# A change to a kernel

A Trainium2 kernel in raw Bass. Each change is traced through the code before it is run; then its result is given, and at the end why.

## The inputs

From the reference program:

~~~python
D_MODEL = 1024
BATCH = 1
SEQ = 512
DEPTH = 2
MIX_WIDTH = D_MODEL
ATTN_WIDTH = MIX_WIDTH // 2
POOL_WIDTH = MIX_WIDTH - ATTN_WIDTH
HEAD_DIM = 64
N_HEADS = ATTN_WIDTH // HEAD_DIM
N_KV_HEADS = 2
GROUP = N_HEADS // N_KV_HEADS
KV_WIDTH = N_KV_HEADS * HEAD_DIM
WINDOW = 128
BLOCK = 128
ROT_DIM = HEAD_DIM // 4
ROPE_THETA = 500000.0
POOL_WINDOWS = (2, 4, 8, 16)
N_POOL_GROUPS = len(POOL_WINDOWS)
POOL_GROUP_WIDTH = POOL_WIDTH // N_POOL_GROUPS
IN_WIDTH = ATTN_WIDTH + 2 * KV_WIDTH + POOL_WIDTH
D_FF = ((int(np.ceil(8 * D_MODEL / 3)) + 255) // 256) * 256
N_MOD = 6
EPS = 1e-6
NEG_INF = -1e30
DEPTH_2 = 1
HG_HEADS = 8
HG_DK = 128
HG_DV = D_MODEL // HG_HEADS
HG_DIM_K = HG_HEADS * HG_DK
HG_DIM_V = HG_HEADS * HG_DV
RET_HEADS = 4
RET_DK = 256
RET_DV = 256
RET_DIM_K = RET_HEADS * RET_DK
RET_DIM_V = RET_HEADS * RET_DV
ROPE_BASE = 10000.0
MAX_POS_OFFSET = 4096
CHUNK = 64
N_GROUPS = 4
EXPERTS_PER_GROUP = 8
N_EXPERTS = N_GROUPS * EXPERTS_PER_GROUP
def setup_inputs(seed=0):
    out = dict(first_inputs(seed))
    for name, value in second_inputs(seed + 1).items():
        if name != "x":
            out[name + "_2"] = value
    return out
def setup_inputs(seed=0):
    import zlib
    import numpy as np
    out = dict(_drawn_inputs(seed))
    spreads = {}
    factors = {'sinks': 2.987, 'b_group_2': 4.411, 'b_router_2': 2.768}
    for name, (base, spread) in spreads.items():
        noise = np.random.default_rng([zlib.crc32(name.encode()), seed]).standard_normal(out[name].shape)
        drawn = base * np.exp(spread * noise) if base else spread * noise
        out[name] = __import__('jax').numpy.asarray(drawn.astype(out[name].dtype))
    for name, factor in factors.items():
        out[name] = (out[name] * factor).astype(out[name].dtype)
    return out
~~~

## The kernel

This version passes the check below. Parts that the changes do not touch are left out, as marked.

~~~python
from contextlib import ExitStack
import concourse.bass as bass
import concourse.mybir as mybir
import numpy as np
from concourse.alu_op_type import AluOpType as ALU
F32 = mybir.dt.float32
I32 = mybir.dt.int32
F32R = mybir.dt.float32r
ACT = mybir.ActivationFunctionType
AXX = mybir.AxisListType.X
P = 128
D = 1024
KD = D // P
S = 512
T = S // P
# ... lines 16 to 42 left out
def layer_units():
    units = [("mod", 0, j) for j in range(MOD_PARTS)]
    for l in range(LAYERS):
        units += [("in", l, j) for j in range(IN_UNITS)]
        for g, (_, at) in enumerate(MOD_GROUPS):
# ... lines 48 to 71 left out
LAST_BLOCK = {q: j for j, (q, _) in enumerate(BLOCKS)}
# ... lines 73 to 104 left out
        self.eng, self.sem, self.n = eng, sem, 0
# ... lines 106 to 111 left out
def shape_constants():
    c = {}
    c["one_row"] = np.zeros((P, 4, P), np.float32)
    for j in range(4):
        c["one_row"][32 * j, j] = 1.0
    c["one_row"] = c["one_row"].reshape(P, -1)
    c["ident"] = np.eye(P, dtype=np.float32)
# ... lines 119 to 158 left out
def build(nc, A, K, out, stop=None):
    with ExitStack() as ctx:
        sems = {}
        def sem(name):
            if name not in sems:
                sems[name] = ctx.enter_context(nc.semaphore(name))
            return sems[name]
# ... lines 166 to 169 left out
        def view(memory, at, shape):
            names = "abcd"[:len(shape)]
            return memory[:, at:at + int(np.prod(shape))].rearrange(
                f"p ({' '.join(names)}) -> p {' '.join(names)}", **dict(zip(names[1:], shape[1:])))
        split_parts = {}
        def view_r(at, shape):
            n = int(np.prod(shape))
            if (at, n) not in split_parts:
                split_parts[at, n] = nc.alloc_sbuf_tensor_at(f"split_{at}_{n}", [P, n], F32R, offset=arena_at + 4 * at)
            return view(split_parts[at, n], 0, shape)
        def take(*shape):
            at = top[0]
            top[0] += int(np.prod(shape))
            assert top[0] <= arena_size, top[0]
            return view(arena, at, shape)
# ... lines 185 to 187 left out
        def take_split(*shape):
            at = align()
            take(2, *shape)
            return view_r(at, (2, *shape))
        psum = ctx.enter_context(nc.psum_tensor("psum", [P, 8, 512], F32))
        def bank(b):
            return psum[:, b, :]
        ring = [take(SLOT) for _ in range(RING)]
# ... lines 196 to 200 left out
        ident = take(P)
# ... lines 202 to 210 left out
        one_row = take(4, P)
# ... lines 212 to 214 left out
        rt = [take(T, ROT_HALF) for _ in range(3)]
# ... lines 216 to 220 left out
        ssq_pre, ssq_post, var, rstd_pre, rstd_post = (take(T) for _ in range(5))
        negm, den, esink, rsum = (take(2, HEADS) for _ in range(4))
# ... lines 223 to 292 left out
        xf_q, xf_k, xb_q, xb_k = (take(4, P) for _ in range(4))
# ... lines 294 to 320 left out
        ln_g, ln_b = ln_gb[:, :, 0], ln_gb[:, :, 1]
# ... lines 322 to 327 left out
        before = take(P)
# ... lines 329 to 336 left out
        cnt, extra, ends, base_e, over_e = (take(EXPERTS) for _ in range(5))
        steps = take(7)
        key_bias, key, place, blocks_e, wide_e, limit_e = (take(EXPERTS) for _ in range(6))
# ... lines 340 to 342 left out
        r4 = [take(T) for _ in range(6)]
# ... lines 344 to 418 left out
        def x_done(l, which, i):
            return T * (2 * l + which) + i + 1
# ... lines 421 to 427 left out
        def _(sp):
            sp.dma_start(ccol, A["c"].rearrange("b (p k) -> p (b k)", p=P)).then_inc(sem("c_in"), 16)
            sp.dma_start(ident, K["ident"]).then_inc(sem("ident_in"), 16)
# ... lines 431 to 481 left out
            for i in range(T):
                sp.wait_ge(sem("x_ready"), x_done(LAYERS - 1, 1, i))
# ... lines 484 to 563 left out
        def mlp_raw(l, p):
            if p < GU_PIECES:
                n, c = UNIT_AT["gu", l, p // 4], p % 4
            else:
                j = max(j for j, (k0, _) in enumerate(DOWN_UNITS) if k0 <= p - GU_PIECES)
# ... lines 569 to 571 left out
        def _(pool):
# ... lines 573 to 575 left out
            for dst, src in ((inv1, K["inv1"]),
                             (pos_i.bitcast(I32), A["positions"].rearrange("b (t p) -> p (b t)", p=P)),
                             (mod_vec.rearrange("p l w a k -> p (l w a k)"), K["mod_vec"]),
                             (one_row.rearrange("p a b -> p (a b)"), K["one_row"]),
# ... lines 580 to 622 left out
            pool.wait_ge(sem("x_ready"), x_done(LAYERS - 1, 1, T - 1))
# ... lines 624 to 639 left out
            for dst, name in ((ln_g[:, 0], "ln1_g_2"), (ln_b[:, 0], "ln1_b_2")):
# ... lines 641 to 648 left out
            for dst, name in ((ln_g[:, 1], "ln2_g_2"), (ln_b[:, 1], "ln2_b_2")):
                pool.dma_start(dst, A[name][0].partition_broadcast(P)).then_inc(sem("ln1_in"), 16)
# ... lines 651 to 689 left out
            C.link(g.tensor_tensor(rank_at, rank_at, rank, ALU.add))
            C.settle()
            for k in range(2):
                g.tensor_tensor(at_k[:, T * k:T * k + T], m_k[:, k], rank_at, ALU.mult).then_inc(sem("routing_pool"), 1)
            pool.wait_ge(sem("routing_dve"), AT)
            for n in range(2 * T):
                g.tensor_scalar(at_onehot[:, n], iota[:, 0:CAP], slot_at[:, n:n + 1], None, ALU.is_equal
                                ).then_inc(sem("routing_pool"), 1)
            for j in range(STATIC):
                if j + 2 <= STATIC:
                    if j + 2 == FIXED:
                        pool.wait_ge(sem("routing_dve"), X_LIST)
                    pool.wait_ge(sem("xs_mm"), j + 1)
                    gather_rows(at(x_list, j + 2), j % 2)
                if j == 0:
                    pool.wait_ge(sem("routing_dve"), Y_LIST)
                pool.wait_ge(sem("y_taken"), j + 1)
                scatter_rows(at(y_list, j), j % 2)
            pool.wait_ge(sem("routing_dve"), TABLE)
            turns = pool.value_load(table_i[0:1, TAB_TURNS:TAB_TURNS + 1].bitcast(I32), min_val=1, max_val=MAX_EXTRA)
            with pool.Fori(0, turns) as i:
                pool.wait_ge(sem("xs_mm"), i + (STATIC + 1))
                pool.sem_inc(sem("store_order"), 1)
                g.tensor_copy(x_now, x_list[:, bass.ds(i + (STATIC + 1), 1)]).then_inc(sem("entry_ready"), 1)
                pool.wait_ge(sem(f"y{LOOP_PAR}_stored"), i * 16 + 16 * LOOP_USES)
                pool.sem_inc(sem("store_order"), 1)
                g.tensor_copy(y_now, y_list[:, bass.ds(i + STATIC, 1)]).then_inc(sem("entry_ready"), 1)
                pool.wait_ge(sem("entry_ready"), i * 2 + 2)
                pool.sem_inc(sem("store_order"), 1)
                gather_rows(x_now, LOOP_PAR)
                pool.wait_ge(sem("y_taken"), i + (STATIC + 1))
                pool.sem_inc(sem("store_order"), 1)
                scatter_rows(y_now, LOOP_PAR)
            pool.wait_ge(sem(f"xrow{LOOP_PAR}_in"), turns * 16 + 16 * (LOOP_USES + 1))
            pool.sem_inc(sem("store_order"), 1)
            def last_root(i):
                pool.wait_ge(sem("tail_act"), SQUARED[i])
                C.link(g.tensor_scalar(lnv[:, i:i + 1], ssq2[:, i:i + 1], 1.0 / D, LN_EPS, ALU.mult, ALU.add))
                C.settle()
                C.link(g.tensor_tensor(rstd[:, i:i + 1], lnv[:, i:i + 1], half, ALU.pow))
                C.settle()
                g.tensor_tensor(shift2[:, i:i + 1], minus_mean[:, i:i + 1], rstd[:, i:i + 1], ALU.mult).then_inc(sem("ln_rstd"), 1)
            def last_bias(i):
                pool.wait_ge(sem("tail_dve"), SCALED[i])
                g.tensor_tensor(x[:, i], x[:, i], ln_b[:, 1], ALU.add).then_inc(sem("x2_pool"), 1)
            last_root(0)
            last_root(1)
            last_bias(0)
            last_root(2)
            last_bias(1)
            last_root(3)
        @block.tensor
        def _(pe):
            def need(kind, l, j):
                n = UNIT_AT[kind, l, j]
                pe.wait_ge(ready[n % RING], loaded_at[n])
                return ring[n % RING]
            def product(out, stationary, moving, start, stop):
                for n, (a, b) in enumerate(((0, 0), (0, 1), (1, 0))):
                    m = nc.tensor.matmul(out, stationary(a), moving(b), start=start and n == 0, stop=stop and n == 2)
                    yield m
            def modulation(g, j):
                b = 7 if g == 0 else 1
                w = need("mod", g, j).rearrange("p (k n) -> p k n", k=2)
                if j == 0 and g:
                    pe.wait_ge(sem("mod_taken"), g)
                for a in range(2):
                    k = 2 * j + a
                    for c in range(4):
                        m = nc.tensor.matmul(psum[32 * c:32 * c + 32, b], crep[:, k], w[:, a, 512 * c:512 * c + 512],
                                             start=k == 0, stop=k == KD - 1)
                m.then_inc(sem("mod_mm"), 1)
            def mod_columns(g, b):
                pe.wait_ge(sem("mod_taken"), g + 1)
                for r in range(4):
                    m = nc.tensor.transpose(psum[:, b, r * P:(r + 1) * P], mod_row[:, MOD_GROUPS[g][0], r * P:(r + 1) * P], ident)
                m.then_inc(sem("modT_mm"), 1)
            def to_features(n, i, b):
                pe.wait_ge(sem("h_row"), T * n + i + 1)
                for k in range(KD):
# ... lines 770 to 775 stand in the diff
            def x_to_features(i):
                pe.wait_ge(sem("x_ready"), x_done(LAYERS - 1, 1, i))
                for k in range(KD):
                    m = nc.tensor.transpose(psum[:, 2 * i + k // 4, (k % 4) * P:(k % 4 + 1) * P],
                                            x[:, i, k * P:(k + 1) * P], ident)
                m.then_inc(sem("xT_mm"), 1)
            pe.wait_ge(sem("dve_consts"), 1)
            modulation(0, 0)
            pe.wait_ge(sem("ident_in"), 16)
            for i in range(T - 1):
                to_features(0, i, 2 * i)
            for j in range(1, MOD_PARTS):
                modulation(0, j)
            mod_columns(0, 6)
            pe.wait_ge(sem("col_ready"), 1)
            for l in range(LAYERS):
                def project(c, i):
                    w = IN_WIDTHS[c]
                    for k in range(KD):
                        if i == 0 and k % 2 == 0:
                            pe.wait_ge(sem("in_lo"), IN_PIECES * l + 4 * c + k // 2 + 1)
                        _, hi, lo = in_piece(l, c, k // 2)
                        for m in product(psum[:, 2 * i + c % 2, 0:w], lambda h: mix_part(h, k)[:, i * P:(i + 1) * P],
                                         lambda h: (hi, lo)[h][:, k % 2], k == 0, k == KD - 1):
                            pass
                        if i == T - 1 and k in (1, 3, 5):
                            m.then_inc(sem("in_taken"), 1)
                    m.then_inc(sem("proj_mm"), 1)
                for i in range(T):
                    if l and i + 1 < T:
                        pe.wait_ge(sem("x_ready"), x_done(l - 1, 1, i + 1))
                        to_features(2 * l, i + 1, 2 * i + 2)
                    elif l == 0 and i == 1:
                        to_features(2 * l, T - 1, 2 * T - 2)
                    features_ready(2 * l, i)
                    project(0, i)
                for c in range(1, IN_UNITS):
                    for i in range(T):
                        if c >= 2:
                            pe.wait_ge(sem("proj_free"), IN_TILES * l + T * (c - 2) + i + 1)
                        project(c, i)
                pe.wait_ge(sem("proj_free"), IN_TILES * (l + 1))
                pe.wait_ge(sem("layer_in"), 64 * l + 64)
                def pool_window(g):
                    for i in range(T):
                        u_i = [proj[:, j, QKV + g * P:QKV + (g + 1) * P] for j in (i, max(i - 1, 0))]
                        o = psum[:, 2 + g % 2, i * P:(i + 1) * P]
                        m = nc.tensor.matmul(o, u_i[0], poolm[:, g, 0 if i else 2], start=True, stop=i == 0)
                        if i:
                            m = nc.tensor.matmul(o, u_i[1], poolm[:, g, 1], start=False, stop=True)
                    m.then_inc(sem("pool_mm"), 1)
                def pool_weights(g):
                    pe.wait_ge(sem("pooled_ready"), 4 * l + (g + 1))
                    if g >= 2:
                        pe.wait_ge(sem("poolT_ready"), 4 * l + (g - 1))
                    nc.tensor.matmul(bank(6 + g % 2), poolw[:, g], pooled[:, g % 2], start=True, stop=True
                                     ).then_inc(sem("poolw_mm"), 1)
                pool_window(0)
                pool_window(1)
                for g in range(POOL_G):
                    pool_weights(g)
                    if g + 2 < POOL_G:
                        pool_window(g + 2)
                pe.wait_ge(sem("rope_done"), l + 1)
                for c in range(6):
                    if c >= 4:
                        pe.wait_ge(sem("qkT_ready"), 6 * l + (c - 3))
                    for i in range(T):
                        src = proj[:, i, c * P:(c + 1) * P] if c < 4 else \
                            kdup[:, i, c - 4].rearrange("p a d -> p (a d)")
                        m = nc.tensor.transpose(psum[:, 2 + c % 4, i * P:(i + 1) * P], src, ident)
                    m.then_inc(sem("qkT_mm"), 1)
                pe.wait_ge(sem("qkT_ready"), 6 * l + 6)
                pe.wait_ge(sem("poolT_ready"), 4 * l + 4)
                def scores(n):
                    k0, nk = (n - 1, 2 * P) if n else (0, P)
                    for jj in range(KVH):
                        if n:
                            pe.wait_ge(sem("score_free"), 16 * l + (4 * (n - 1) + 2 * jj + 2))
                        for j in (2 * jj, 2 * jj + 1):
                            for a in range(2):
                                half = slice(64 * a, 64 * a + 64)
                                m = nc.tensor.matmul(psum[:, 4 + 2 * jj + a, (j % 2) * nk:(j % 2 + 1) * nk],
                                                     qkT[half, j, n * P:(n + 1) * P],
                                                     qkT[half, 4 + jj, k0 * P:k0 * P + nk], start=True, stop=True)
                                if j % 2:
                                    m.then_inc(sem("score_mm"), 1)
                def attend(n):
                    nk = 2 if n else 1
                    pe.wait_ge(sem("probs_ready"), 4 * l + (n + 1))
                    for g in range(4):
                        if 4 * n + g >= 2:
                            pe.wait_ge(sem("probsT_ready"), 16 * l + (4 * n + g - 1))
                        for a in range(2):
                            for b in range(nk):
                                m = nc.tensor.transpose(psum[:, 2 + g % 2, (a * nk + b) * P:(a * nk + b + 1) * P],
                                                        probs[:, n % 2, 2 * g + a, b * P:(b + 1) * P], ident)
                        m.then_inc(sem("probsT_mm"), 1)
                    pe.wait_ge(sem("probsT_ready"), 16 * l + (4 * n + 4))
                    if n:
                        pe.wait_ge(sem("attnT_ready"), 4 * l + n)
                    for h in range(HEADS):
                        v0 = HEADS * HD + KVH * HD + (h // GROUP) * HD
                        o = psum[64 * (h % 2):64 * (h % 2) + 64, 0, (h // 2) * P:(h // 2 + 1) * P]
                        for b in range(nk):
                            m = nc.tensor.matmul(o, proj[:, n - nk + 1 + b, v0:v0 + HD], probsT[:, h, b],
                                                 start=b == 0, stop=b == nk - 1)
                    m.then_inc(sem("attn_mm"), 1)
                groups = [g for g, (_, at) in enumerate(MOD_GROUPS) if g and (g >= 4) == (l > 0)]
                parts = [(g, j) for g in groups for j in range(MOD_PARTS)]
                per_gap = len(parts) // T
                scores(0)
                for n in range(T):
                    if n + 1 < T:
# ... lines 890 to 895 stand in the diff
                pe.wait_ge(sem("gate_row"), l + 1)
                for j in range(4):
                    nc.tensor.matmul(bank(4 + j), one_row[:, j], gate_row, start=True, stop=True
                                     ).then_inc(sem("gate_mm"), 1)
                pe.wait_ge(sem("attnT_ready"), 4 * l + 4)
                w_halves = [need("out", l, c).rearrange("p (k n) -> p k n", k=KD) for c in range(OUT_UNITS)]
                for i in range(T):
                    if i == 1:
                        pe.wait_ge(sem("col_ready"), 3 + l)
                    if i >= 2:
                        pe.wait_ge(sem("x_ready"), x_done(l, 0, i - 2))
                    for c in range(OUT_UNITS):
                        for k in range(KD):
                            m = nc.tensor.matmul(bank(2 * (i % 2) + c), mixT[:, k, i * P:(i + 1) * P], w_halves[c][:, k],
                                                 start=k == 0, stop=k == KD - 1)
                            if c == 1 and k == KD // 2 - 1 and i:
                                if i >= 3:
                                    features_ready(2 * l + 1, i - 3)
                                elif i == 1:
                                    pe.wait_ge(sem("gate_taken"), l + 1)
# ... lines 916 to 922 stand in the diff
                        pe.wait_ge(sem("actT_ready"), GU_UNITS * l + (u - 1))
                    for a in range(2):
                        for half in range(2):
                            p = 4 * u + 2 * a + half
                            pe.wait_ge(sem("mlp_lo"), MLP_PIECES * l + (p + 1))
                            w = mlp_pieces[mlp_at(p)].rearrange("p h (k n) -> p h k n", k=4)
                            for c in range(2):
                                for k in range(4):
                                    kk = 4 * half + k
                                    for n, m in enumerate(product(bank(4 * (u % 2) + 2 * a + c),
                                                                  lambda h: w[:, h, k, c * P:(c + 1) * P],
                                                                  lambda h: hT_part(h, kk), kk == 0, kk == KD - 1)):
                                        if c == k == n == 0:
                                            m.then_inc(sem("mlp_started"), 1)
                    m.then_inc(sem("gu_mm"), 1)
                pe.wait_ge(sem("actT_ready"), GU_UNITS * l + GU_UNITS)
                def down(k, i):
                    p = GU_PIECES + k
                    if i == 0:
                        pe.wait_ge(sem("mlp_lo"), MLP_PIECES * l + (p + 1))
                        pe.wait_ge(sem("acts_lo"), KF * l + (k + 1))
                    w, a_k = mlp_pieces[mlp_at(p)], act_pieces[mlp_at(p) % 4]
                    for c in range(2):
                        for n, m in enumerate(product(bank(2 * i + c), lambda h: a_k[:, h, i * P:(i + 1) * P],
                                                      lambda h: w[:, h, c * 512:(c + 1) * 512],
                                                      k == 0, k == KF - 1)):
                            if i == c == n == 0:
                                m.then_inc(sem("mlp_started"), 1)
                    if k == KF - 1:
                        m.then_inc(sem("down_mm"), 1)
                for k in range(KF - 4):
                    for i in range(T):
                        down(k, i)
                for i in range(T):
                    if i == T - 1:
                        if l + 1 < LAYERS:
                            pe.wait_ge(sem("x_ready"), x_done(l, 1, 0))
                            to_features(2 * l + 2, 0, 0)
                        else:
                            x_to_features(0)
                    for k in range(KF - 4, KF):
# ... lines 964 to 969 stand in the diff
                _, hi, lo = piece
                for k in range(KD):
                    for m in product(bank(b), lambda h: (hi, lo)[h][:, k, cols], lambda h: xT_part(h, k), k == 0, k == KD - 1):
                        pass
                return m
            def hg_chunk(h, b, what):
                pe.wait_ge(sem("piece_lo"), 5 * h + what + 1)
                features_times(what, hg_piece(b, what), slice(0, P)).then_inc(sem("hgp_mm"), 1)
            def hg_tokens(h):
                pe.wait_ge(sem("vT_ready"), h + 1)
                for i in range(T):
                    m = nc.tensor.transpose(psum[:, 4, i * P:(i + 1) * P], vT[:, i * P:(i + 1) * P], ident)
                m.then_inc(sem("vt_mm"), 1)
            def hg_free(h, what):
                if what == 0:
                    pe.wait_ge(sem("hgp_taken"), 2 * h - 1)
                elif what in (1, 2):
                    pe.wait_ge(sem("hg_sig"), 4 * h - 2 + (what - 1))
                elif what == 3:
                    pe.wait_ge(sem("hgp_taken"), 2 * h)
                else:
                    pe.wait_ge(sem("v_ready"), h)
                    pe.wait_ge(sem("sum_taken"), h)
            def next_chunk(h, b, what, last):
                if last:
                    if what < 4:
                        ret_qk(0, what)
                    return
                hg_free(h + 1, what)
                hg_chunk(h + 1, 1 - b, what)
            def ret_qk(r, what):
                pe.wait_ge(sem("piece_lo"), RET_PIECES + 4 * r + what // 2 + 1)
                if r == 0:
                    hg_free(HG, what)
                else:
                    pe.wait_ge(sem("rsc_ready"), 4 * (r - 1) + what + 1)
                features_times(what, ret_piece(4 * r + what // 2), slice(what % 2, RDK, 2)).then_inc(sem("retp_mm"), 1)
            def hg_norm_sum(h):
                pe.wait_ge(sem("dve_consts"), 3)
                pe.wait_ge(sem("osq_ready"), h + 1)
                pe.wait_ge(sem("v_ready"), min(h + 2, HG))
                nc.tensor.matmul(bank(4), ones, osq, start=True, stop=True).then_inc(sem("hgs_mm"), 1)
            def hg_level(h, l):
                pe.wait_ge(sem("kq_ready"), 8 * h + (LEVELS - l + 1))
                if l >= LEVELS - 2:
                    pe.wait_ge(sem("row_ready"), 4 * h + (LEVELS - 1 - l + 3))
                else:
                    pe.wait_ge(sem("level_taken"), 7 * h + (LEVELS - 2 - l))
                for i in range(T):
                    ts = slice(i * P, (i + 1) * P)
                    rhs = lev_qk[:, l % 2, 0, ts] if l else q_h[:, ts]
                    m = nc.tensor.matmul(psum[:, 5 + (LEVELS - 1 - l) % 2, ts], lev_qk[:, l % 2, 1, ts], rhs,
                                         start=True, stop=True)
                m.then_inc(sem("hgs_mm"), 1)
            def hg_rows(h):
                pe.wait_ge(sem("kq_ready"), 8 * h + 1)
                for s in range(T):
                    if s >= 2:
                        pe.wait_ge(sem("row_ready"), 4 * h + (s - 1))
                    far_f, far_b = xf_q[:, 2:4].rearrange("p a t -> p (a t)"), xb_q[:, 2:4].rearrange("p a t -> p (a t)")
                    own = (s, 1, lev_qk[:, 1, 1, s * P:(s + 1) * P], lev_qk[:, 1, 0, s * P:(s + 1) * P])
                    products = {
                        0: [own, (1, 1, xf_k[:, 0], xf_q[:, 0]), (2, 2, xf_k[:, 2], far_f)],
                        1: [(0, 1, xb_k[:, 0], xb_q[:, 0]), own, (2, 2, xf_k[:, 3], far_f)],
                        2: [(0, 2, xb_k[:, 2], far_b), own, (3, 1, xf_k[:, 1], xf_q[:, 1])],
                        3: [(0, 2, xb_k[:, 3], far_b), (2, 1, xb_k[:, 1], xb_q[:, 1]), own],
                    }[s]
                    for t, n, lhs, rhs in products:
                        m = nc.tensor.matmul(psum[:, 5 + s % 2, t * P:(t + n) * P], lhs, rhs, start=True, stop=True)
                    m.then_inc(sem("hgs_mm"), 1)
            def hg_out(h):
                pe.wait_ge(sem("level_taken"), 7 * h + 7)
                pe.wait_ge(sem("v_ready"), h + 1)
                pe.wait_ge(sem("hg_out"), h + 1)
                for i in range(T):
                    m = nc.tensor.matmul(bank(7), v_h[:, i], scoresT[:, i], start=i == 0, stop=i == T - 1)
                m.then_inc(sem("o_mm"), 1)
            def hg_head(h, b, first=False, last=False):
                next_chunk(h, b, 0, last)
                if not first:
# ... lines 1050 to 1080 left out
            def ret_tokens(r):
                pe.wait_ge(sem("vT_ready"), HG + 2 * r + 2)
                for i in range(T):
                    for a in range(2):
                        m = nc.tensor.transpose(psum[:, 4 + i // 2, (i % 2) * RDK + a * P:(i % 2) * RDK + (a + 1) * P],
                                                rvT[:, a, i * P:(i + 1) * P], ident)
# ... lines 1087 to 1100 left out
                        m = nc.tensor.matmul(bank(4 + a), rv[:, s, a * P:(a + 1) * P], rscT[:, s],
                                             start=s == 0, stop=s == T - 1)
                    m.then_inc(sem("ro_mm"), 1)
            def ret_norm_sum(r):
                pe.wait_ge(sem("rosq_ready"), r + 1)
                pe.wait_ge(sem("rgate_ready"), min(r + 2, RH))
                for a in range(2):
                    m = nc.tensor.matmul(bank(6), ones, o_sq[:, a], start=a == 0, stop=a == 1)
                m.then_inc(sem("rsum_mm"), 1)
            ret_gate(0)
            pe.wait_ge(sem("v_ready"), HG)
            pe.wait_ge(sem("sum_taken"), HG + 1)
            ret_v(0)
            for r in range(RH):
                ret_scores(r)
                ret_tokens(r)
                if r + 1 < RH:
                    for what in range(4):
                        ret_qk(r + 1, what)
                ret_out(r)
                if r + 1 < RH:
                    ret_gate(r + 1)
                    ret_v(r + 1)
                ret_norm_sum(r)
            for p in range(32):
                n, j, side = p // 8, p % 4, p % 8 // 4
                if n:
                    if side == 0:
                        pe.wait_ge(sem("gsig_ready"), 4 * (n - 1) + j + 1)
                    else:
                        pe.wait_ge(sem("merge_taken"), 4 * (n - 1) + j + 1)
                elif side == 0:
                    pe.wait_ge(sem("rsc_ready"), 4 * RH)
                else:
                    pe.wait_ge(sem("rsum_taken"), RH)
                    pe.wait_ge(sem("rgate_ready"), RH)
                pe.wait_ge(sem("piece_lo"), MERGE_PIECES + p + 1)
                if side == 0:
                    m = features_times(j, merge_piece(p), slice(0, P))
                else:
                    pe.wait_ge(sem("operand_lo"), 2 * (n // 2) + 2)
                    _, hi, lo = merge_piece(p)
                    for k in range(KD):
                        for m in product(bank(4 + j), lambda h: (hi, lo)[h][:, k],
                                         lambda h: (branch_hi, branch_lo[n // 2])[h][k // 4][:, k % 4], k == 0, k == KD - 1):
                            pass
                m.then_inc(sem("merge_mm"), 1)
            def x1_features(i):
                pe.wait_ge(sem("x1_ready"), i + 1)
                if i:
                    pe.wait_ge(sem("xT_ready"), T + i)
                for k in range(KD):
                    m = nc.tensor.transpose(psum[:, 4 + k // 4, (k % 4) * P:(k % 4 + 1) * P], x[:, i, k * P:(k + 1) * P], ident)
                m.then_inc(sem("xT_mm"), 1)
            def x1_logits(i):
                if i == 0:
                    pe.wait_ge(sem("route_in"), 112)
                pe.wait_ge(sem("xT_ready"), T + i + 1)
                for k in range(KD):
                    m = nc.tensor.matmul(psum[:, 6, i * NL:(i + 1) * NL], x1T[:, i % 2, k], wr[:, k], start=k == 0, stop=k == KD - 1)
                m.then_inc(sem("routing_mm"), 1)
            for i in range(T):
                if i >= 2:
                    pe.wait_ge(sem("x_summed"), i - 1)
                elif i == 0:
                    pe.wait_ge(sem("gsig_ready"), 16)
                for k in range(KD):
                    if i == 0:
                        pe.wait_ge(sem("piece_lo"), OUT_PIECES + k + 1)
                        pe.wait_ge(sem("operand_lo"), 4 + k + 1)
                    _, hi, lo = out_piece(k)
                    for c in range(2):
                        for m in product(bank(2 * (i % 2) + c),
                                         lambda h: (hT_hi, merged_lo)[h][k // 4][:, k % 4, i * P:(i + 1) * P],
                                         lambda h: (hi, lo)[h][:, 512 * c:512 * c + 512], k == 0, k == KD - 1):
                            pass
                m.then_inc(sem("mix2_mm"), 1)
                if i == 1:
                    pe.wait_ge(sem("merge_taken"), 16)
                    x1_features(0)
# ... lines 1181 to 1189 stand in the diff
            for j in range(T):
                later = m_sum[:, j].rearrange("p (a e) -> p a e", a=1).to_broadcast([P, T - j, EXPERTS])
# ... lines 1192 to 1197 stand in the diff
                    for half in range(2):
# ... lines 1199 to 1204 stand in the diff
                    pe.wait_ge(sem("routing_pool"), 2 + n + 1)
                    for half in range(2):
                        m = nc.tensor.matmul(psum[CAP * half:CAP * half + CAP, 7, 0:ROW_BLOCKS], at_onehot[:, n], block_entry[:, n],
                                             start=n == 0, stop=n == 2 * T - 1)
                m.then_inc(sem("routing_mm"), 1)
            def block_features(j, par, rows, lag):
                pe.wait_ge(sem(f"xrow{par}_in"), rows)
                if lag:
                    pe.wait_ge(sem("xs_ready"), j + (1 - lag))
                for c in range(KD // 2):
                    m = nc.tensor.transpose(psum[:, par, c * P:(c + 1) * P], xrow[:, par, c:512:KD // 2], ident)
                m.then_inc(sem("xs_mm"), 1)
            def block_up(j, par, pair, loaded, lag, second=None):
                pe.wait_ge(sem(f"up{pair}_loaded"), loaded)
                pe.wait_ge(sem("xs_ready"), j + 1)
                if lag:
                    pe.wait_ge(sem("mg_ready"), j + (1 - lag))
                for k in range(KD):
                    if k == KD // 2 and second is not None:
                        pe.wait_ge(sem("up_late"), second)
                    for half in range(2):
                        m = nc.tensor.matmul(psum[CAP * half:CAP * half + CAP, 2 + par], xsT[:, par, k % 4, CAP * (k // 4):CAP * (k // 4) + CAP],
                                             w13_half(pair, k, half), start=k == 0, stop=k == KD - 1)
                m.then_inc(sem("h_mm"), 1)
            def block_gated(j, par, lag, frees=False):
                pe.wait_ge(sem("mg_ready"), j + 1)
                if lag:
                    pe.wait_ge(sem("mgT_ready"), j + (1 - lag))
                for c in range(2):
                    m = nc.tensor.transpose(psum[:, 4 + par, c * P:(c + 1) * P], mg[:, par, c * P:(c + 1) * P], ident)
                    if c == 0 and frees:
                        m.then_inc(sem("up_free"), 1)
                m.then_inc(sem("mgT_mm"), 1)
            def block_down(j, par, slot, loaded, lag, second=None):
                pe.wait_ge(sem(f"down{slot}_loaded"), loaded)
                pe.wait_ge(sem("mgT_ready"), j + 1)
                if lag:
                    pe.wait_ge(sem("y_taken"), j + (1 - lag))
                for k in range(DE // P):
                    if k == DE // P // 2 and second is not None:
                        pe.wait_ge(sem("down_late"), second)
                    for half in range(2):
                        m = nc.tensor.matmul(psum[CAP * half:CAP * half + CAP, 6 + par],
                                             mgT[:, par, k % 2, CAP * (k // 2):CAP * (k // 2) + CAP],
                                             w2s[slot][:, k, 512 * half:512 * half + 512],
                                             start=k == 0, stop=k == DE // P - 1)
                m.then_inc(sem("y_mm"), 1)
            block_features(0, 0, 16, 0)
            for j, (q, _) in enumerate(BLOCKS):
                par, lag, loads = j % 2, 2 if j >= 2 else 0, q // SLOTS + 1
                block_up(j, par, q % SLOTS, 32 * loads, lag)
                block_features(j + 1, 1 - par, 16 * ((j + 1) // 2 + 1), 2 if j >= 1 else 0)
                block_gated(j, par, lag, frees=j == LAST_BLOCK[LOOP_FREES])
                block_down(j, par, q % SLOTS, 16 * loads, lag)
                if j == 0:
                    lists()
                if j == LAST_BLOCK[LOOP_FREES]:
                    pe.wait_ge(sem("y_mm"), j + 1)
                    pe.sem_inc(sem("down_free"), 1)
            pe.wait_ge(sem("routing_dve"), TABLE)
            turns = pe.value_load(table_i[0:1, TAB_TURNS:TAB_TURNS + 1].bitcast(I32), min_val=1, max_val=MAX_EXTRA)
            with pe.Fori(0, turns) as i:
                j, loads = i + STATIC, (EXPERTS - 1) // SLOTS + 1
                block_up(j, LOOP_PAR, LOOP_SLOT, i * 32 + 32 * loads, 1, second=i * 32 + 32)
                block_features(j + 1, LOOP_PAR, i * 16 + 16 * (LOOP_USES + 2), 1)
                block_gated(j, LOOP_PAR, 1, frees=True)
                block_down(j, LOOP_PAR, LOOP_SLOT, i * 16 + 16 * loads, 1, second=i * 16 + 16)
                pe.wait_ge(sem("y_mm"), i + (STATIC + 1))
                pe.sem_inc(sem("down_free"), 1)
        @block.scalar
        def _(act):
            C = Chain(act, sem("act_order"))
            act.wait_ge(sem("c_in"), 16)
            nc.scalar.activation(csil, ccol, ACT.Silu).then_inc(sem("act_consts"), 1)
            squares = {"pre_sq": 0, "post_sq": 0}
            def square(name, src, dst):
                for done, count in squares.items():
                    if count:
                        act.wait_ge(sem(done), count)
                nc.scalar.activation(sq_junk.rearrange("p (a n) -> p a n", a=2), src, ACT.Square, accum_out=dst
                                     ).then_inc(sem(name), 1)
                squares[name] += 1
            def pre_square(n, i):
                act.wait_ge(sem("x_ready" if n else f"x{i}_in"), T * (n - 1) + i + 1 if n else 16)
# ... lines 1289 to 1293 left out
            def to_hT(n, i):
# ... lines 1295 to 1299 left out
                if n:
                    act.wait_ge(sem("x_ready"), x_done(l, 0, i) if which else x_done(l - 1, 1, min(i + 1, T - 1)))
# ... lines 1302 to 1313 left out
            def in_hi(l, c, q):
                raw, hi, _ = in_piece(l, c, q)
# ... lines 1316 to 1351 left out
            for l in range(LAYERS):
# ... lines 1353 to 1371 left out
                def take_probsT(n):
                    nk = 2 if n else 1
                    for g in range(4):
                        act.wait_ge(sem("probsT_mm"), 16 * l + (4 * n + g + 1))
                        nc.scalar.activation(probsT[:, 2 * g:2 * g + 2, 0:nk],
                                             bank(2 + g % 2)[:, 0:2 * nk * P].rearrange("p (h b t) -> p h b t", h=2, b=nk),
                                             ACT.Copy).then_inc(sem("probsT_ready"), 1)
# ... lines 1379 to 1382 left out
                groups = [g for g, (_, at) in enumerate(MOD_GROUPS) if g and (g >= 4) == (l > 0)]
# ... lines 1384 to 1443 left out
            def hg_split(h, c):
                raw, hi, _ = hg_piece(h % 2, c)
# ... lines 1446 to 1455 left out
            def ret_split(u):
                raw, hi, _ = ret_piece(u)
# ... lines 1458 to 1465 left out
            def merge_split(p):
                raw, hi, _ = merge_piece(p)
# ... lines 1468 to 1474 left out
            def out_split(k):
                raw, hi, _ = out_piece(k)
# ... lines 1477 to 1722 left out
        def _(dve):
# ... lines 1724 to 1762 left out
            def to_hT(n, i):
# ... lines 1764 to 1768 left out
                if n:
                    dve.wait_ge(sem("x_ready"), x_done(l, 0, i) if which else x_done(l - 1, 1, min(i + 1, T - 1)))
# ... lines 1771 to 1791 left out
            def post_norm(n, i):
# ... lines 1793 to 1797 left out
                if i:
                    dve.wait_ge(sem("x_ready"), T * n + i)
# ... lines 1800 to 1806 left out
                v.tensor_tensor(x[:, i], x[:, i], tmp_row.rearrange("p a b -> p (a b)"), ALU.add).then_inc(sem("x_ready"), 1)
# ... lines 1808 to 1826 left out
            for l in range(LAYERS):
                groups = [g for g, (_, at) in enumerate(MOD_GROUPS) if g and (g >= 4) == (l > 0)]
# ... lines 1829 to 1942 left out
            for i in range(T):
                dve.wait_ge(sem("xT_ready"), i + 1)
                for q in range(2):
# ... lines 1946 to 1948 left out
                    m.then_inc(sem("xT_split"), 1) if q else C.link(m)
# ... lines 1950 to 2230 left out
            def layer_norm(i, n, count, done):
# ... lines 2232 to 2234 left out
                C.link(v.scalar_tensor_tensor(out=x[:, i], in0=x[:, i], scalar=mv[:, i, 0:1], in1=ln_g[:, n],
# ... lines 2236 to 2240 left out
            for i in range(T):
                dve.wait_ge(sem("mix2_mm"), i + 1)
                dve.wait_ge(sem("x_kept"), 32 * T)
                v.scalar_tensor_tensor(out=x[:, i], in0=x[:, i], scalar=ALPHA,
                                       in1=psum[:, 2 * (i % 2):2 * (i % 2) + 2].rearrange("p a b -> p (a b)"),
                                       op0=ALU.mult, op1=ALU.add).then_inc(sem("x_summed"), 1)
                dve.wait_ge(sem("x_summed"), i + 1)
                norm_stats(i)
                layer_norm(i, 0, i + 1, sem("x1_ready"))
            def bc(a, *shape):
                return a.to_broadcast([P, *shape])
# ... lines 2252 to 2444 left out
            def last_gain(i):
                dve.wait_ge(sem("tail_act"), NORMED[i])
                dve.wait_ge(sem("ln1_in"), 32)
                v.tensor_tensor(x[:, i], x[:, i], ln_g[:, 1], ALU.mult).then_inc(sem("tail_dve"), 1)
# ... lines 2449 to 2461 left out
def kernel(**inputs):
# ... lines 2463 to 2466 left out
    for name, a in inputs.items():
        a = np.ascontiguousarray(a)
        arrays["in_" + name] = a
        A[name] = nc.dram_tensor("in_" + name, a.shape, mybir.dt.from_np(a.dtype), kind="ExternalInput").ap()
    for name, a in {**shape_constants(), **laid_out(inputs)}.items():
        arrays["const_" + name] = a
        K[name] = nc.dram_tensor("const_" + name, a.shape, F32, kind="ExternalInput").ap()
# ... lines 2474 to 2477 left out
~~~

## The check

Each version is built for the chip and then run in the instruction-level simulator with its race detector on. The run must end, and the outputs must be finite and agree with the reference within bounds. A version can fail by a data race, a semaphore race, a deadlock, NaN or inf, wrong values, a read of memory that it has not written, or a refusal by the build. The simulator fills memory that was never written with NaN and refuses most reads of bytes that still belong to an earlier tile.

## Change 1, to the kernel above

~~~diff
--- before.py
+++ after.py
@@ -770,6 +770,10 @@
                     m = nc.tensor.transpose(psum[:, b + k // 4, (k % 4) * P:(k % 4 + 1) * P],
                                             xr[:, i % 2, k * P:(k + 1) * P], ident)
                 m.then_inc(sem("tr_mm"), 1)
+            def keep_warm(times, b, row):
+                for _ in range(times):
+                    nc.tensor.matmul(psum[:, b, 0:row.shape[1]], ident, row, start=True, stop=True)
+            ones_row = one_row.rearrange("p a b -> p (a b)")
             def features_ready(n, i):
                 pe.wait_ge(sem("hT_act"), 2 * (T * n + i + 1))
                 pe.wait_ge(sem("hT_dve"), T * n + i + 1)
@@ -890,6 +894,9 @@
                         scores(n + 1)
                     for g, j in parts[per_gap * n:per_gap * (n + 1)]:
                         modulation(g, j)
+                    if l and n < T - 1:
+                        pe.wait_ge(sem("probsT_ready"), 16 * l + 4 * n)
+                        keep_warm(3, 2, ones_row)
                     attend(n)
                 for b, g in enumerate(groups[1:]):
                     mod_columns(g, 2 + b)
@@ -916,7 +923,10 @@
                                 to_features(2 * l + 1, i - 1, 4 + 2 * ((i - 1) % 2))
                     m.then_inc(sem("out_mm"), 1)
                 features_ready(2 * l + 1, T - 3)
+                pe.wait_ge(sem("x_ready"), x_done(l, 0, T - 2))
+                keep_warm(6, 0, ones_row)
                 to_features(2 * l + 1, T - 1, 6)
+                keep_warm(4, 0, ones_row)
                 features_ready(2 * l + 1, T - 1)
                 for u in range(GU_UNITS):
                     if u >= 2:
@@ -964,6 +974,8 @@
                         down(k, i)
             for i in range(1, T):
                 x_to_features(i)
+            pe.wait_ge(sem("xT_split"), 1)
+            keep_warm(12, 0, ident)
             pe.wait_ge(sem("xT_split"), T)
             seen = arrivals
             def features_times(b, piece, cols):
@@ -1181,9 +1193,15 @@
                 elif i >= 2:
                     x1_logits(i - 2)
                     x1_features(i - 1)
+            pe.wait_ge(sem("x_summed"), T - 1)
+            pe.wait_ge(sem("ln1_in"), 64)
+            row = ln_g[:, 1, 0:512]
+            keep_warm(1, 0, row)
             x1_logits(T - 2)
             x1_features(T - 1)
+            keep_warm(1, 0, row)
             x1_logits(T - 1)
+            keep_warm(6, 0, row)
             pe.wait_ge(sem("routing_dve"), ONEHOTS)
             nc.tensor.matmul(psum[:, 7, 0:(T + 1) * EXPERTS], before, m_sum.rearrange("p t e -> p (t e)"),
                              start=True, stop=False)
@@ -1192,6 +1210,7 @@
                 m = nc.tensor.matmul(psum[:, 7, (j + 1) * EXPERTS:(T + 1) * EXPERTS].rearrange("p (t e) -> p t e", e=EXPERTS),
                                      ones, later, start=False, stop=j == T - 1)
             m.then_inc(sem("routing_mm"), 1)
+            keep_warm(1, 0, row)
             for e in range(FIXED):
                 pe.wait_ge(sem("routing_dve"), FIRST_AT + e)
                 for i in range(T):
@@ -1199,6 +1218,7 @@
                         m = nc.tensor.matmul(psum[CAP * half:CAP * half + CAP, 7 - 2 * e, FIRST_COL:FIRST_COL + 1],
                                              first_at[:, e, i], first_entry[:, i, e:e + 1], start=i == 0, stop=i == T - 1)
                 m.then_inc(sem("routing_mm"), 1)
+            keep_warm(6, 0, row)
             def lists():
                 for n in range(2 * T):
                     pe.wait_ge(sem("routing_dve"), ENTRIES + n // T)
~~~

### Trace

1. The hunks in order.
 - Hunk 1 adds `keep_warm(times, b, row)`: matmuls of `ident` against `row` into `psum[:, b, 0:row.shape[1]]`, with `start=True, stop=True`. `ones_row` is a 512-column view of `one_row`.
 - Hunk 2, attention with `l` = 1 and n = 0..2: a wait on `probsT_ready`, then three matmuls into bank 2.
 - Hunk 3, after the output projection: a wait on `x_ready`, six matmuls into bank 0, `to_features` into banks 6 and 7, four more into bank 0.
 - Hunk 4: a wait `xT_split` >= 1, then twelve 128-column matmuls into bank 0.
 - Hunk 5: waits `x_summed` >= T - 1 and `ln1_in` >= 64, `row = ln_g[:, 1, 0:512]`, then 1, 1 and 6 matmuls into bank 0.
 - Hunks 6 and 7: one and six more into bank 0.

2. Operand legality. `ident` is `take(P)`, so [128, 128] fp32 in SBUF; `one_row` is `take(4, P)`, so the view is [128, 512]. The output is 512 fp32, exactly one 2 KiB bank, which is the limit the Trainium skill's PSUM page gives for one matmul. `first_mm` clears bits only in the bank written, on the quadrants written, so the open modulation group in bank 1 keeps its sum. No SBUF is added. Legal.

3. Who wrote `one_row` and `ident`? PE waits `ident_in` >= 16 at its start. `one_row` is loaded by Pool. Its first new read is in layer 1, after `nc.tensor.matmul(bank(4 + j), one_row[:, j], gate_row, ...)` ran in layer 0 on the same queue, behind whatever wait covers it. In hunk 3 the read with `l` = 0 also follows that gate matmul in the same layer. No new exposure.

4. Hunk 2, bank 2: can a reader still be there?
 - n = 0: the last writers were the q/k transposes c = 0 and c = 4 (`2 + c % 4` = 2). PE has passed `qkT_ready` >= 6l + 6, and `poolT_ready` >= 4l + 4 for the pool windows. The wait 16 + 0 is the total left by layer 0.
 - n = 1: `attend(0)` used bank 2 for g = 0 and 2. The wait 16 + 4 needs ACT to have emptied all four groups, and `attend(0)` itself waits for 20.
 - n = 2: the wait is 24, again one that `attend(1)` already required.
 `scores(n + 1)` uses banks 4 to 7, modulation bank 1 and attention output bank 0. The transposes that overwrite bank 2 next are on the same engine, and the PSUM page says matmuls complete in program order. Closed.

5. Hunk 3, bank 0. The projection of i = 2 writes banks 0 and 1, and i = 3 writes 2 and 3. The new wait is `x_done(l, 0, 2)` = 8l + 3, reached when DVE's `post_norm` for i = 2 makes its last update of `x[:, 2]`. The statistics that update needs come from the same bank, so earlier reads feed it.
 Can this wait stall PE in a cycle? At i = 3 the loop already calls `to_features(2 * l + 1, i - 1, ...)`, which waits `h_row` for row 2, and that row is made from `x[:, 2]` after the update. The value is met already. The transposes go to banks 6 and 7. After the four extra matmuls the first gate/up product (u = 0) takes bank 0 with `start` on the same queue. Closed.

6. Hunk 4, bank 0. `x_to_features(0)` filled banks 0 and 1; i = 1..3 fill banks 2 to 7. DVE waits `xT_ready` >= 1, then does q = 0 and q = 1, and only q = 1 increments `xT_split`. Is the q = 0 read finished at the count of 1? The PSUM page gives strict FIFO for VectorE's queue, so q = 0 has finished when q = 1 completes and raises `xT_split`; lines 1946-1948, which would show more, are left out. The ACT side signals `xT_ready` before DVE begins. Next, `features_times` starts a fresh group on bank 0 on the same queue. The later wait for T only raises the count. Closed as far as printed.

7. Hunk 5, bank 0. The mix loop writes banks 0 and 1 for i = 0 and 2. `x_summed` >= 3 means DVE's third `scalar_tensor_tensor`, the reader of i = 2, has completed. i = 3 sits in banks 2 and 3, features in 4 and 5, logits in 6. DVE raises `x_summed` to 3 needing only `mix2_mm` >= 3 and earlier row work: `x1_features(0)` was issued at i = 1, and `x1_features(i - 1)` follows within the loop. PE can meet this wait.

8. Hunk 5, the other wait: `pe.wait_ge(sem("ln1_in"), 64)`. Who increments `ln1_in`? The printed increment is in the Pool loop `for dst, name in ((ln_g[:, 1], "ln2_g_2"), (ln_b[:, 1], "ln2_b_2"))`, with `pool.dma_start(...).then_inc(sem("ln1_in"), 16)`. Two trips give 32. Does the preceding loop over `ln1_g_2` and `ln1_b_2` raise the same semaphore? Its body is left out, so the consumers must tell.

9. The printed consumer is `last_gain`: `dve.wait_ge(sem("ln1_in"), 32)` and then `x[:, i] * ln_g[:, 1]`. `last_bias` on Pool reads `ln_b[:, 1]` behind `tail_dve`, which follows `last_gain`. So 32 guards both tensors of index 1.
 - If the total were 64, a wait of 32 could be met by the index-0 pair, and the DMA page says a count reached by other transfers does not show that a given one landed. The passing code would then need a further wait that is not printed.
 - If the total is 32, that guard is exact: two DMAs of 16, with the name counting the norm by its index 1 in `ln_g[:, 1]`.
 The second reading fits every printed line. No later hunk adds a DMA to that semaphore, and the change touches no Pool line. Under it PE asks for 64 from a semaphore that ends at 32.

10. Consequence. PE stops before `x1_logits(T - 2)`. `routing_mm` then stays short, so routing never gets all its logits, and Pool's and DVE's expert waits are never met. No instruction behind the PE wait can raise `ln1_in`. This holds on every schedule.

11. Hunks 6 and 7. Bank 0 stays idle until `block_features(0, 0, 16, 0)` writes it on the same queue, and the routing groups are in banks 7, 5 and 3. `row` is [128, 512] contiguous fp32. The `stop=True` matmuls in bank 0 do not touch the bits of bank 7. Closed.

12. Weighing. The PSUM banks are free at every new site. The one fault that stands is the count 64 on `ln1_in`, where printed lines give 32 and the guard of the same data uses 32. Its weak point is the hidden body of the index-0 loop; if that loop also adds 32, nothing else printed fails. The forecast is a hang at that wait.

Verdict before the run: it deadlocks (chance of passing: 36 in 100).

### Result

The version deadlocked.

~~~text
DeadlockException: Deadlock detected!
simulate(): machine quiescent with 52 timeline(s) still parked — deadlock:
  core 0 I-10475: parked on SemWait { wait: SyncWait { sync_type: semaphore, id: 158, ant_name: Some("ln1_in"), wait_mode: sem_ge_imm, wait_value: Some(64), wait_reg: None }, receive_overhead_ns: 29 }
  core 0 I-1230: parked on SemWait { wait: SyncWait { sync_type: semaphore, id: 126, ant_name: Some("routing_dve"), wait_mode: sem_ge_imm, wait_value: Some(6), wait_reg: None }, receive_overhead_ns: 8 }
  core 0 I-14153: parked on SemWait { wait: SyncWait { sync_type: semaphore, id: 202, ant_name: Some("xT_mm"), wait_mode: sem_ge_imm, wait_value: Some(8), wait_reg: None }, receive_overhead_ns: 4 }
[cut]
~~~

## Trying a fix

Steps 8 to 10 found this fault: I-10475 is the new PE wait for `ln1_in` at 64, while the two printed transfers of 16 give 32. `xT_mm` at 8 needs `x1_features(T - 1)`, behind that wait. The repair must ask for 32.

~~~diff
--- before.py
+++ after.py
@@ -1195,5 +1195,5 @@
                     x1_features(i - 1)
             pe.wait_ge(sem("x_summed"), T - 1)
-            pe.wait_ge(sem("ln1_in"), 64)
+            pe.wait_ge(sem("ln1_in"), 32)
             row = ln_g[:, 1, 0:512]
             keep_warm(1, 0, row)
~~~

Two full increments of 16 show that both index-1 vectors have landed, so `row` is loaded before PE reads it, as `last_gain` already relies on. PE then goes on to the last two rows and the routing products. The remaining risk is a left-out Pool wait before those two loads that itself needs work behind this PE wait, or a fault in hunks 6 and 7 that the hang hid. Both look unlikely. Chance of passing: 83 in 100.

The patched version passed the check.

The run confirms that `ln1_in` reaches 32 and that PE's read of `row` after it shows no race in the simulator; the patched version was not run on a chip. The patch cures the fault and gives up no part of the change. No other printed wait asks `ln1_in` for 64. The hunks passed only together, so none is proven alone. The forecast's Pool risk was a guess at left-out lines.

## Why change 1 failed

A wait must not ask for more than the increments supply: that rule comes from the code and the message. The printed consumer `last_gain` kept to it before the change by asking for exactly what the Pool loop gives, and no PE wait on `ln1_in` is printed there. On a chip, not run, PE would stop too; the Trainium skill's page on debugging hangs lists unsatisfiable semaphore waits as a cause of kernel hangs.

The trace in hindsight. Step 9 decided it, by setting the 32 of `last_gain` against the two DMAs counted in step 8. One sentence of step 3 is false: the first new read of `one_row` is not in layer 1, because hunk 3 already reads it with `l` = 0, earlier than hunk 2's read with `l` = 1. The step's conclusion stands, since that read also follows the gate matmul of layer 0.

Step 9 and step 12 left open whether the loop over `ln1_g_2` also raises `ln1_in`; its body is not printed. The runs settle what matters: 64 is not reached while PE waits, and the read after 32 passes. Step 10's consequence is confirmed by the parked wait for `xT_mm` at 8.

Step 5 (the reads in `post_norm` and the making of the row that `to_features` takes), step 6 (lines of the split) and step 11 (the value of `FIXED` and the layout of `ln_gb`) rested on left-out lines; the patched version keeps those instructions unchanged, and shows no fault there in the simulator.

To carry over. When a change adds a wait on an existing semaphore, add up the increments that can arrive without any work behind the new wait; the new number must not exceed that total. Where a producer is not printed, the value that other consumers of the same tensor wait for is a hint, not a proof.
